# A change to a kernel

A Trainium2 kernel in raw Bass. Each change is traced through the code before it is run; then its result is given, and at the end why.

## The inputs

From the reference program:

~~~python
D_MODEL = 1024
BATCH = 1
SEQ = 512
DEPTH = 2
DEC_BATCH = 8
DEC_SEQ = 4
PAST_LEN = 4096
PAGE_SIZE = 128
N_A_LAYERS = DEPTH // 2
N_B_LAYERS = DEPTH - N_A_LAYERS
CONV_WIDTH = 31
D_FF = 4 * D_MODEL
N_HEADS = 8
QK_NOPE_DIM = 128
QK_ROPE_DIM = 64
V_HEAD_DIM = 128
Q_LORA = 768
KV_LORA = 256
ROPE_BASE = 10000.0
Q_BLOCK = 128
RMS_EPS = 1e-6
LN_EPS = 1e-5
ATTN_SCALE = (QK_NOPE_DIM + QK_ROPE_DIM) ** -0.5
kernel_name = 'yoco_conformer_conv_mla_decoder_step'
_drawn_inputs = setup_inputs
def setup_inputs(seed: int = 0) -> dict:
    key = jax.random.key(seed)
    ks = iter(jax.random.split(key, 40))
    f32 = jnp.float32
    n_pages = PAST_LEN // PAGE_SIZE
    n_used = DEC_BATCH * n_pages
    n_phys = (n_used * 5) // 4
    def nrm(shape, scale):
        return jax.random.normal(next(ks), shape, f32) * scale
    def gain(shape):
        return 1.0 + nrm(shape, 0.05)
    na, nbl = N_A_LAYERS, N_B_LAYERS
    d = D_MODEL
    page_table = jax.random.permutation(next(ks), n_phys)[:n_used].reshape(DEC_BATCH, n_pages).astype(jnp.int32)
    return {
        'x_prompt': nrm((BATCH, SEQ, d), 1.0),
        'x_sample': nrm((DEC_BATCH, DEC_SEQ, d), 1.0),
        'state_conv': nrm((na, DEC_BATCH, CONV_WIDTH - 1, d), 0.5),
        'cache_ckv': nrm((n_phys, PAGE_SIZE, KV_LORA), 1.0),
        'cache_kpe': nrm((n_phys, PAGE_SIZE, QK_ROPE_DIM), 1.0),
        'page_table': page_table,
        'g_mix': gain((DEPTH, d)),
        'g_ffn': gain((DEPTH, d)),
        'w_up': nrm((DEPTH, d, D_FF), d ** -0.5),
        'w_down': nrm((DEPTH, D_FF, d), 0.5 * D_FF ** -0.5),
        'w_pw1': nrm((na, d, 2 * d), d ** -0.5),
        'b_pw1': nrm((na, 2 * d), 0.02),
        'w_dw': nrm((na, CONV_WIDTH, d), CONV_WIDTH ** -0.5),
        'b_dw': nrm((na, d), 0.02),
        'g_cln': gain((na, d)),
        'b_cln': nrm((na, d), 0.02),
        'w_pw2': nrm((na, d, d), d ** -0.5),
        'b_pw2': nrm((na, d), 0.02),
        'g_kv_in': gain((d,)),
        'w_dkv': nrm((d, KV_LORA), d ** -0.5),
        'g_ckv': gain((KV_LORA,)),
        'w_kr': nrm((d, QK_ROPE_DIM), d ** -0.5),
        'w_uk': nrm((KV_LORA, N_HEADS, QK_NOPE_DIM), KV_LORA ** -0.5),
        'w_uv': nrm((KV_LORA, N_HEADS, V_HEAD_DIM), KV_LORA ** -0.5),
        'w_dq': nrm((nbl, d, Q_LORA), d ** -0.5),
        'g_q': gain((nbl, Q_LORA)),
        'w_uq': nrm((nbl, Q_LORA, N_HEADS * QK_NOPE_DIM), Q_LORA ** -0.5),
        'w_qr': nrm((nbl, Q_LORA, N_HEADS * QK_ROPE_DIM), Q_LORA ** -0.5),
        'w_o': nrm((nbl, N_HEADS * V_HEAD_DIM, d), (N_HEADS * V_HEAD_DIM) ** -0.5),
        'g_final': gain((d,)),
    }
def setup_inputs(seed=0):
    import zlib
    import numpy as np
    out = dict(_drawn_inputs(seed))
    spreads = {}
    factors = {'cache_ckv': 2.77,
     'cache_kpe': 5.254,
     'b_pw1': 2.716,
     'b_cln': 4.382,
     'b_pw2': 2.711,
     'g_q': 8.0}
    for name, (base, spread) in spreads.items():
        noise = np.random.default_rng([zlib.crc32(name.encode()), seed]).standard_normal(out[name].shape)
        drawn = base * np.exp(spread * noise) if base else spread * noise
        out[name] = __import__('jax').numpy.asarray(drawn.astype(out[name].dtype))
    for name, factor in factors.items():
        out[name] = (out[name] * factor).astype(out[name].dtype)
    return out
~~~

## The kernel

This version passes the check below. Parts that the changes do not touch are left out, as marked.

~~~python
from contextlib import ExitStack
import concourse.bass as bass
import numpy as np
from concourse import mybir
F32 = mybir.dt.float32
F32R = mybir.dt.float32r
I32 = mybir.dt.int32
ALU = mybir.AluOpType
ACT = mybir.ActivationFunctionType
AX = mybir.AxisListType
P = 128
D = 1024
DC = D // P
NP = 512
NB, NT = 8, 4
NS = NB * NT
T = NP + NS
HALF = T // 2
FF = 4096
FB = FF // D
TAPS = 31
HIST = TAPS - 1
NH = 8
ROPE = 64
QL, KL = 768, 256
QC, KC = QL // P, KL // P
PAST, PAGE = 4096, 128
PAGES = PAST // PAGE
RPC = 8
CK = P * RPC
CPS = PAST // CK
NCH = NB * CPS
KG = 9
SCALE = float((P + ROPE) ** -0.5)
BIG = 3.0e38
RMS_EPS, LN_EPS = 1e-6, 1e-5
ROPE_BASE = 10000.0
VEC, at = {}, 0
for name, n in (("g_mix0", DC), ("g_ffn0", DC), ("g_kv", DC), ("g_mix1", DC), ("g_ffn1", DC), ("g_final", DC),
                ("b_pw1", 2 * DC), ("b_dw", DC), ("g_cln", DC), ("b_cln", DC), ("b_pw2", DC), ("g_ckv", KC),
                ("g_q", QC), ("w_dw", DC * TAPS)):
    VEC[name] = at
    at += n
NVEC = at
CON, at = {}, 0
for name, n in (("ident", P), ("ones", P), ("mask", NP), ("maskn", NB * NS), ("fold", NS)):
    CON[name] = at
    at += n
NCON = at
class Seq:
    def __init__(self, eng, sem, lag=0, n=0):
        self.eng, self.sem, self.n, self.lag, self.term = eng, sem, n - lag, 0, None
    def __call__(self, k=1):
        self.n += k
        if self.term is not None:
            self.eng.wait_ge(self.sem, self.term + self.n)
        elif self.n > 0:
            self.eng.wait_ge(self.sem, self.n)
    def enter(self, i, per):
        self.term, self.start, self.per = i * per, self.n, per
    def leave(self, trips):
        assert self.n - self.start == self.per, (self.n - self.start, self.per)
        self.n, self.term = self.start + self.per * trips, None
class Unit:
    def __init__(self, kind, n, nk, block=None, col=0, c=0):
        self.kind, self.n, self.nk, self.block, self.col, self.c = kind, n, nk, block, col, c
def plan():
    units, blocks = [], []
    def block(name, n, k, cols, dmas=1):
        blocks.append(dict(name=name, n=n, k=k, cols=cols, dmas=dmas, last=None))
        return len(blocks) - 1
    def pairs(kind, count, name=None, key=lambda c: c):
        for c in range(0, count, 2):
            b = block(name or kind, key(c), DC, 2 * P)
            units.extend([Unit(kind, c + j, DC, b, j * P) for j in range(2)])
    def mlp(layer):
        for f in range(FB):
            for kind in ("up", "down"):
                pairs(kind, DC, f"{kind}{layer}", lambda c, f=f: (f, c))
# ... lines 80 to 87 left out
    def project(h):
        if h % 2 == 0:
            units.append(Unit("qr", h // 2, QC, block("qr", h // 2, QC, P), 0))
            block("uq", h, QC, 2 * P)
        units.append(Unit("uq", h, QC, len(blocks) - 1, (h % 2) * P))
    def absorb(h):
        units.extend([Unit("uk", h, 1, c=c) for c in range(KC)])
# ... lines 95 to 108 left out
    for n, b in enumerate(blocks):
        need[n % 2] += 16 * b["dmas"]
        b["landed"] = need[n % 2]
    return units, blocks
def decoder_program(nc, xT, hist, vecs, cons, rope_tab, rows0, page_table, cache_ckv, cache_kpe, w_pw1, w_pw2, w_up, w_down,
                    w_dkv, w_kr, w_dq, w_uq, w_qr, w_ukT, w_uv, w_o,
                    o_y, o_convp, o_convs, o_ckv, o_kpe):
    units, blocks = plan()
    NU = len(units)
# ... lines 118 to 121 left out
    U_AT, U_UVS, U_WO = at_u["qr", 0, 0], at_u["uvs", 0, 0], at_u["wo", 0, 0]
    ML = [U_PW2 + DC, U_WO + DC]
    MB = [units[m].block for m in ML]
    PER = 2 * DC
    LASTF = [m + (FB - 1) * PER for m in ML]
    with ExitStack() as ctx:
        def sb(name, shape, dt=F32, to=ctx):
            return to.enter_context(nc.sbuf_tensor(name, shape, dt))
        def sem(name):
            return ctx.enter_context(nc.semaphore(name))
        x = sb("x", [P, DC, T])
        mh, ml = sb("mh", [P, DC, T], F32R), sb("ml", [P, DC, T], F32R)
        raw = sb("raw", [P, 2, DC * 2 * P])
        wh, wl = sb("wh", [P, 2, D], F32R), sb("wl", [P, 2, D], F32R)
        t0, t1 = sb("t0", [P, T]), sb("t1", [P, T])
# ... lines 137 to 147 left out
        ps = ctx.enter_context(nc.psum_tensor("ps", [P, 8, 512], F32))
# ... lines 149 to 170 left out
        smp_mem = ExitStack()
        nat = sb("nat", [P, 3, RPC * KL], F32, smp_mem)
        kp = sb("kp", [P, 3, RPC * ROPE], F32, smp_mem)
        vs = sb("vs", [P, 2, RPC, 2, KL], F32R, smp_mem)
        kth, ktl = sb("kth", [P, 5, 512], F32R, smp_mem), sb("ktl", [P, 5, 512], F32R, smp_mem)
        ss = sb("ss", [NS, 2, CK + NS], F32, smp_mem)
        slo = sb("slo", [NS, 2, 512], F32, smp_mem)
        slon = sb("slon", [NS, NS], F32, smp_mem)
        pts = sb("pts", [P, RPC + 1, 2, NS], F32R, smp_mem)
        olo, osum = t0[0:2 * NS, 0:KL], t1[0:2 * NS, 0:KL]
        def oc(b, k):
            at = (slice(0, 2 * NS), slice((k % 2) * KL, (k % 2 + 1) * KL))
            return sq[at[0], k // 2, at[1]] if b % 2 == 0 else (acc if k < 2 else rstd)[at]
        osh, osl = sb("osh", [P, KC, NH, NS], F32R, smp_mem), sb("osl", [P, KC, NH, NS], F32R, smp_mem)
        mx, den = sb("mx", [NS, 2, CPS], F32, smp_mem), sb("den", [NS, 2, CPS], F32, smp_mem)
        nmx = sb("nmx", [NS, 2], F32, smp_mem)
        e_m, e_d, e_w, e_t = sb("e_m", [NS, 2], F32, smp_mem), sb("e_d", [NS, CPS], F32, smp_mem), sb("e_w", [NS, CPS], F32, smp_mem), sb("e_t", [NS, CPS], F32, smp_mem)
        wn = sb("wn", [2 * NS, CPS], F32, smp_mem)
        smp_mem.close()
        last_mem = ExitStack()
        xh2, xl2 = sb("xh2", [P, DC, T], F32R, last_mem), sb("xl2", [P, DC, T], F32R, last_mem)
        yo = sb("yo", [P, DC, T], F32, last_mem)
        last_mem.close()
        s_con, s_x, s_hist, s_idx, s_att = (sem(n) for n in ("s_con", "s_x", "s_hist", "s_idx", "s_att"))
        w_in = [sem("w_in0"), sem("w_in1")]
        w_hi, w_lo = sem("w_hi"), sem("w_lo")
        mm, freed = sem("mm"), sem("freed")
        src, hi, lo = sem("src"), sem("hi"), sem("lo")
        sq_src, sq_out, sq_used = sem("sq_src"), sem("sq_out"), sem("sq_used")
        sum_mm, root = sem("sum_mm"), sem("root")
        setup, dve_at, act_at, pool_at = sem("setup"), sem("dve_at"), sem("act_at"), sem("pool_at")
        gate_in, gate = sem("gate_in"), sem("gate")
        u_out, v_out, mean_mm, y_in = sem("u_out"), sem("v_out"), sem("mean_mm"), sem("y_in")
        rot_in, rot = sem("rot_in"), sem("rot")
        vt_mm, vt_hi, vt_lo = sem("vt_mm"), sem("vt_hi"), sem("vt_lo")
        kcopy = sem("kcopy")
        q_hi = sem("q_hi")
        sc_mm, sc_max, pr_exp, pr_out = sem("sc_mm"), sem("sc_max"), sem("pr_exp"), sem("pr_out")
        pt_mm, pt_hi, pt_lo = sem("pt_mm"), sem("pt_hi"), sem("pt_lo")
        pv_mm, pv_hi, pv_lo = sem("pv_mm"), sem("pv_hi"), sem("pv_lo")
        uv_hi = sem("uv_hi")
        c_in = [sem(f"c_in{i}") for i in range(3)]
        vs_hi, vs_lo = sem("vs_hi"), sem("vs_lo")
        kt_mm, kt_hi, kt_lo = sem("kt_mm"), sem("kt_hi"), sem("kt_lo")
        ks_mm, ks_lo, ks_sum, ks_max, ks_exp = (sem(n) for n in ("ks_mm", "ks_lo", "ks_sum", "ks_max", "ks_exp"))
        kn_mm, kn_lo = sem("kn_mm"), sem("kn_lo")
        kp_mm, kp_hi, kp_lo = sem("kp_mm"), sem("kp_hi"), sem("kp_lo")
        ko_mm, ko_lo, ko_sum = sem("ko_mm"), sem("ko_lo"), sem("ko_sum")
        e_diff, e_exp, e_wn, e_dup, e_sum, e_mm, e_hi = (
            sem(n) for n in ("e_diff", "e_exp", "e_wn", "e_dup", "e_sum", "e_mm", "e_hi"))
        y_out, s_out = sem("y_out"), sem("s_out")
        ident = con[:, CON["ident"]:CON["ident"] + P]
        ones = con[:, CON["ones"]:CON["ones"] + P]
        cos, sin = rope[:, 0, :], rope[:, 1, :]
        fold = con[0:2 * NS, CON["fold"]:CON["fold"] + NS]
        def V(name, c=0):
            return vec[:, VEC[name] + c:VEC[name] + c + 1]
        def mask_prompt(i):
            return con[:, CON["mask"] + 384 - P * i:CON["mask"] + 512]
        def kslot(w, g):
            if g % KG < 5:
                return (kth, ktl)[w][:, g % KG, :]
            e = g % KG - 5
            return (wh, wl)[w][:, e // 2, (e % 2) * 512:(e % 2 + 1) * 512]
        def mask_new(b):
            return con[0:NS, CON["maskn"] + NS * b:CON["maskn"] + NS * (b + 1)]
        def halves(ap):
            return ap.rearrange("p (a b) -> p a b", a=2)
        def acc_of(u):
            return ps[:, 2 * (u % 2):2 * (u % 2) + 2, 0:HALF]
        def f32(ap):
            return ap.bitcast(F32)
        RING = (0, 1, 2, 7)
        SUMS, MEAN = ps[:, 6:8, 0:HALF], ps[:, 4:6, 0:HALF]
        POFF = [0, P, 3 * P, 6 * P]
        TOFF = [0, 4 * P, 7 * P, 9 * P]
        TW = [4 * P, 3 * P, 2 * P, P]
        PSN = 2 * P
        def weight(w, u):
            un = units[u]
            return w[:, u % 2, 0:un.nk * P].rearrange("p (c m) -> p c m", c=un.nk)
        def weight_raw(u):
            un = units[u]
            if un.kind == "uk":
                return wuk[:, un.n:un.n + 1, un.c * P:(un.c + 1) * P]
            if un.kind in ("uv", "uvs"):
                return wuv[:, :, un.n, :]
            b = blocks[un.block]
            place = raw[:, un.block % 2, 0:b["k"] * b["cols"]].rearrange("p (c m) -> p c m", c=b["k"])
            return place[:, :, un.col:un.col + P]
        NORMS = [DC, DC, DC, DC, KC, QC, DC, DC]
        PROJ = [([at_u["qr", h // 2, 0]] if h % 2 == 0 else []) + [at_u["uq", h, 0]] for h in range(NH)]
        ABS = [[at_u["uk", h, c] for c in range(KC)] for h in range(NH)]
        block = ctx.enter_context(nc.Block())
        @block.sync
        def _(sp):
            def place_of(n):
                b = blocks[n]
                return raw[:, n % 2, 0:b["k"] * b["cols"]].rearrange("p (c m) -> p c m", c=b["k"])
            def load(n, split=None, f=None):
                b, name, i = blocks[n], blocks[n]["name"], blocks[n]["n"]
                if split is not None:
                    sp.wait_ge(w_lo, split)
                if name == "pw1":
                    parts = [(j * P, w_pw1[:, j * D + i * P:j * D + (i + 1) * P]) for j in range(2)]
                elif name == "kr":
                    parts = [(j * ROPE, w_kr) for j in range(2)]
                elif name[:2] == "up":
                    parts = [(0, w_up[int(name[2])][:, bass.ds(f * D + i[1] * P, 2 * P)])]
                elif name[:4] == "down":
                    parts = [(0, w_down[int(name[4])][bass.ds(f * D, D), i[1] * P:(i[1] + 2) * P])]
                elif name == "dkv":
                    parts = [(0, w_dkv)]
                else:
                    w = dict(pw2=w_pw2, dq=w_dq, uq=w_uq, qr=w_qr, wo=w_o)[name]
                    parts = [(0, w[:, i * P:i * P + b["cols"]])]
                for col, w in parts:
                    sp.dma_start(place_of(n)[:, :, col:col + w.shape[1]],
                                 w.rearrange("(c p) m -> p c m", p=P)).then_inc(w_in[n % 2], 16)
            def split(n):
                return blocks[n - 2]["last"] + 1 if n >= 2 else None
            sp.dma_start(con[:, :], cons).then_inc(s_con, 16)
            sp.dma_start(vec[:, :], vecs).then_inc(s_con, 16)
            sp.dma_start(x[:, :, :], xT).then_inc(s_x, 16)
            load(0)
            load(1)
            sp.dma_start(exs[:, :, :, 0:HIST].rearrange("p c b t -> p (c b) t"),
                         hist.rearrange("p c b t -> p (c b) t")).then_inc(s_hist, 16)
            sp.dma_start(pt[:, :], page_table).then_inc(s_idx, 16)
            sp.dma_start(r0[:, :], rows0).then_inc(s_idx, 16)
            sp.dma_start(wuv[:, :, :, :], w_uv.rearrange("(c p) h v -> p c h v", p=P)).then_inc(s_att, 16)
            for n in range(2, MB[0]):
                load(n, split(n))
            sp.wait_ge(u_out, 2 * DC)
            sp.dma_start(o_convp, ext[:, :, NP:NP + HIST]).then_inc(s_out, 16)
            sp.dma_start(o_convs.rearrange("p c b t -> p (c b) t"),
                         exs[:, :, :, NT:NT + HIST].rearrange("p c b t -> p (c b) t")).then_inc(s_out, 16)
            def mlp(layer):
                with sp.Fori(0, FB - 1) as f:
                    for j in range(DC):
                        load(MB[layer] + j, f * PER + (ML[layer] + 2 * j - 2), f)
                for j in range(DC):
                    n = MB[layer] + (FB - 1) * DC + j
                    load(n, split(n), FB - 1)
            mlp(0)
            sp.wait_ge(s_out, 32)
            sp.dma_start(wuk[:, :, :], w_ukT).then_inc(s_att, 16)
            sp.dma_start(rope[:, :, :], rope_tab).then_inc(s_att, 16)
            for n in range(MB[0] + FB * DC, units[U_WO].block):
                if blocks[n]["name"] == "qr" and blocks[n]["n"] == 0:
                    sp.wait_ge(lo, 5 * DC + FB * DC + 3)
                    sp.dma_start(o_ckv, kv[:, 0:KC, :]).then_inc(s_out, 16)
                    sp.dma_start(o_kpe, kv[0:ROPE, KC, :]).then_inc(s_out, 16)
                load(n, split(n))
            for n in range(units[U_WO].block, MB[1]):
                load(n, split(n))
            mlp(1)
            for c in range(DC):
                sp.wait_ge(y_out, c + 1)
                sp.dma_start(o_y[:, c, :], yo[:, c, :]).then_inc(s_out, 16)
            sp.wait_ge(s_out, 64 + 16 * DC)
        @block.gpsimd
        def _(pool):
            pf = nc.gpsimd
            def low(u, written=None):
                pool.wait_ge(w_hi, u + 1 if written is None else written)
                pf.tensor_tensor(weight(wl, u), weight_raw(u), f32(weight(wh, u)), ALU.subtract).then_inc(w_lo, 1)
            def mlp(layer):
                with pool.Fori(0, FB - 1) as i:
                    for j in range(PER):
                        low(ML[layer] + j, i * PER + (ML[layer] + j + 1))
                for j in range(PER):
                    low(LASTF[layer] + j)
            pool.wait_ge(s_idx, 32)
            for k in range(CPS):
                pf.tensor_scalar(rows[:, :, k], pt[:, :], float(PAGE // RPC), None, ALU.mult).then_inc(pool_at, 1)
            pool.wait_ge(pool_at, CPS)
            for b in range(NB):
                pf.tensor_tensor(rows[:, b, :], rows[:, b, :], r0[:, :], ALU.add).then_inc(pool_at, 1)
            for u in range(ML[0]):
                low(u)
            mlp(0)
            for u in range(LASTF[0] + PER, U_UVS):
                low(u)
            pool.wait_ge(pool_at, CPS + NB)
            pool.wait_ge(freed, U_UVS)
            ck = cache_ckv.rearrange("n (s r) l -> (n s) (r l)", r=RPC)
            kk = cache_kpe.rearrange("n (s r) l -> (n s) (r l)", r=RPC)
            def gather(j):
                if j >= 3:
                    pool.wait_ge(vs_lo, 2 * (j - 2))
                    pool.wait_ge(kt_mm, 5 * (j - 2))
                at = rows[:, j // CPS, j % CPS:j % CPS + 1]
                pf.indirect_dma_start(nat[:, j % 3, :], None, ck, bass.IndirectOffsetOnAxis(ap=at, axis=0)
                                      ).then_inc(c_in[j % 3], 16)
                pf.indirect_dma_start(kp[:, j % 3, :], None, kk, bass.IndirectOffsetOnAxis(ap=at, axis=0)
                                      ).then_inc(c_in[j % 3], 16)
            for j in range(3):
                gather(j)
            for j in range(NCH):
                if j >= 1 and j + 2 < NCH:
                    gather(j + 2)
                n = nat[:, j % 3, :].rearrange("p (r l) -> p r l", r=RPC)
                for half in range(2):
                    pool.wait_ge(vs_hi, 2 * j + half + 1)
                    r = slice(half * RPC // 2, (half + 1) * RPC // 2)
                    pf.tensor_tensor(vs[:, j % 2, r, 1, :], n[:, r, :], f32(vs[:, j % 2, r, 0, :]), ALU.subtract).then_inc(vs_lo, 1)
            for u in range(U_UVS, ML[1]):
                low(u)
            mlp(1)
        @block.scalar
        def _(act):
            af = nc.scalar
            src_, lo_sq, root_in = Seq(act, src), Seq(act, sq_used, 2), Seq(act, sum_mm)
            sq_in, gate_ = Seq(act, sq_src), Seq(act, gate_in)
            own = Seq(act, act_at)
            def high(u, landed=None, over=None):
                un = units[u]
                if un.block is None:
                    act.wait_ge(s_att, 48)
                else:
                    act.wait_ge(w_in[un.block % 2], blocks[un.block]["landed"] if landed is None else landed)
                if u >= 2:
                    act.wait_ge(mm, u - 1 if over is None else over)
                af.activation(weight(wh, u), weight_raw(u), ACT.Copy).then_inc(w_hi, 1)
            def ahead(u):
                if u + 2 < NU and u + 2 not in (U_UVS, U_UVS + 1):
                    high(u + 2)
            def split_hi(dst, a, scale=1.0):
                af.activation(dst, a, ACT.Copy, scale=scale).then_inc(hi, 1)
            nsq = [0]
            def square(a):
                lo_sq()
                af.activation(sq[:, nsq[0] % 2, :], a, ACT.Square).then_inc(sq_out, 1)
                nsq[0] += 1
            def root_of(dim, e=0, to=None):
                root_in()
                af.activation(halves(to or rstd[:, :]), SUMS, ACT.Sqrt, bias=eps[:, e:e + 1],
                              scale=1.0 / dim).then_inc(root, 1)
            def rotate():
                for k in range(4):
                    af.activation(t1[32 * k:32 * k + 32, :], t0[32 * (k ^ 1):32 * (k ^ 1) + 32, :], ACT.Copy).then_inc(rot, 1)
            act.wait_ge(s_con, 32)
            act.wait_ge(setup, 2)
# ... lines 415 to 436 left out
            def new_x(u, dst, g):
                ahead(u)
                c = units[u].n
                act.wait_ge(freed, u + 1)
                split_hi(dst[:, c, :], x[:, c, :], V(g, c))
                square(x[:, c, :])
# ... lines 443 to 445 left out
            def mlp(layer):
                with act.Fori(0, FB - 1) as i:
                    src_.enter(i, DC)
                    for j in range(PER):
                        u2 = ML[layer] + j + 2
                        high(u2, i * (DC // 2 * 16) + blocks[units[u2].block]["landed"], i * PER + (u2 - 1))
                        if j < DC:
                            src_()
                            split_hi(mh[:, j, :], t1[:, :])
                src_.leave(FB - 1)
                for j in range(DC):
                    ahead(LASTF[layer] + j)
                    src_()
                    split_hi(mh[:, j, :], t1[:, :])
# ... lines 460 to 478 left out
            for g in range(2):
                vt_()
                af.activation(vh[:, 2 * g:2 * g + 2, :].rearrange("p a b -> p (a b)"), ps[:, 4 + g, :], ACT.Copy).then_inc(vt_hi, 1)
            vt_()
            af.activation(v_new[:, 0, :], ps[0:NS, 6, 0:KL], ACT.Copy).then_inc(vt_hi, 1)
            act.wait_ge(lo, 5 * DC + FB * DC + 3)
            af.activation(k_new[:, :, 0, :], f32(kh[:, :, NP:T]), ACT.Copy).then_inc(kcopy, 1)
            af.activation(k_new[:, :, 1, :], f32(kl[:, :, NP:T]), ACT.Copy).then_inc(kcopy, 1)
            for c in range(QC):
                ahead(U_DQ + c)
# ... lines 489 to 492 left out
            LO_AT = 5 * DC + FB * DC + 3 + QC
            def project(h):
                for u in PROJ[h]:
                    ahead(u)
                    act.wait_ge(freed, u + 1)
                    if units[u].kind == "qr":
                        rotate()
                        src_()
                        split_hi(xh[:, QC, :], t0[:, :])
                    else:
                        split_hi(xh[:, QC + 1, :], t0[:, :])
                        if h % 2 == 0:
                            act.wait_ge(lo, LO_AT + h + h // 2 + 1)
                            for e in range(2):
                                for part, a in enumerate((xh, xl)):
                                    for half in range(2):
                                        af.activation(
                                            qs[64 * half:64 * half + 64, 2, :, part, NT * (h + e):NT * (h + e + 1)],
                                            f32(a[64 * e:64 * e + 64, QC, NP:T]).rearrange("p (b t) -> p b t", t=NT),
                                            ACT.Copy).then_inc(kcopy, 1)
            def absorb(h):
                for c, u in enumerate(ABS[h]):
                    ahead(u)
                    act.wait_ge(mm, u + 1)
                    bank = 2 * (u % 2)
                    af.activation(qh[:, c, :], ps[:, bank, :], ACT.Copy).then_inc(q_hi, 1)
                    af.activation(qs[:, c, :, 0, NT * h:NT * h + NT], ps[:, bank + 1, 0:NS].rearrange("p (b t) -> p b t", t=NT),
                                  ACT.Copy).then_inc(q_hi, 1)
            max_, pt_, pv_ = Seq(act, sc_max), Seq(act, pt_mm), Seq(act, pv_mm)
            def softmax(i):
                max_()
                p = pr[:, POFF[i]:POFF[i] + P * (i + 1)]
                af.activation(p, p, ACT.Exp, bias=stat[:, 1, i:i + 1], scale=SCALE,
                              accum_out=stat[:, 2, i:i + 1]).then_inc(pr_exp, 1)
# ... lines 527 to 530 left out
            for h in range(NH):
# ... lines 532 to 535 left out
                for j in range(4):
                    pt_()
                    af.activation(pth[:, TOFF[j]:TOFF[j] + TW[j]], ps[:, 4 + j, 0:TW[j]], ACT.Copy).then_inc(pt_hi, 1)
                if h + 1 < NH:
                    absorb(h + 1)
                for c in range(KC):
                    pv_()
                    af.activation(oh[:, c, :], ps[:, 6 + c, :], ACT.Copy).then_inc(pv_hi, 1)
                if h + 1 < NH:
                    softmax(0)
                    softmax(1)
                u = at_u["uv", h, 0]
                ahead(u)
                act.wait_ge(mm, u + 1)
                af.activation(mh[:, h, 0:NP], ps[:, 2 * (u % 2), :], ACT.Copy).then_inc(uv_hi, 1)
                if h + 1 < NH:
                    softmax(2)
                    softmax(3)
            act.wait_ge(freed, U_UVS)
            kt_, ks_, kn_, kp_, ko_ = (Seq(act, s) for s in (kt_mm, ks_mm, kn_mm, kp_mm, ko_mm))
            slo_, olo_, kmax = Seq(act, ks_sum, 2), Seq(act, ko_sum, 1), Seq(act, ks_max)
            ring = [0]
            def keys(j, groups):
                if j >= NCH:
                    return
                for g in groups:
                    n = 5 * j + g
                    if n >= KG:
                        act.wait_ge(ks_mm, 2 * ((n - KG) // 5) + (2 if (n - KG) % 5 > 1 else 1))
                    kt_()
                    af.activation(kslot(0, n), ps[:, RING[ring[0] % 4], :], ACT.Copy).then_inc(kt_hi, 1)
                    ring[0] += 1
            def scores_low(g):
                ks_()
                slo_()
                af.activation(slo[:, g, :], ps[NS:2 * NS, 3 + g, :], ACT.Copy).then_inc(ks_lo, 1)
            def values_high(j, half):
                if half == 0:
                    act.wait_ge(c_in[j % 3], 32 * (j // 3 + 1))
                    if j >= 2:
                        act.wait_ge(ko_mm, j - 1)
                r = slice(half * RPC // 2, (half + 1) * RPC // 2)
                af.activation(vs[:, j % 2, r, 0, :], nat[:, j % 3, :].rearrange("p (r l) -> p r l", r=RPC)[:, r, :], ACT.Copy).then_inc(vs_hi, 1)
            keys(0, range(5))
            for j in range(NCH + 4):
                keys(j + 1, (0, 1))
                if 1 <= j <= NCH:
                    i = j - 1
                    w = CK + NS * (i % CPS == CPS - 1)
                    kmax()
                    af.activation(ss[:, i % 2, 0:w], ss[:, i % 2, 0:w], ACT.Exp, bias=nmx[:, i % 2:i % 2 + 1], scale=SCALE,
                                  accum_out=den[:, (i // CPS) % 2, i % CPS:i % CPS + 1]).then_inc(ks_exp, 1)
                if j > CPS and j % CPS == 1:
                    act.wait_ge(e_diff, j // CPS)
                    af.activation(e_w[:, :], e_d[:, :], ACT.Exp, scale=SCALE).then_inc(e_exp, 1)
                if 2 <= j <= NCH + 1:
                    ko_()
                    olo_()
                    af.activation(olo[:, :], ps[0:2 * NS, 6, 0:KL], ACT.Copy).then_inc(ko_lo, 1)
                if j < NCH:
                    scores_low(0)
                keys(j + 1, (2,))
                if 1 <= j <= NCH:
                    kp_()
                    if j >= 2:
                        act.wait_ge(ko_mm, j - 1)
                    af.activation(pts[:, 0:RPC, 0, :], ps[:, 5, 0:RPC * NS].rearrange("p (r q) -> p r q", q=NS),
                                  ACT.Copy).then_inc(kp_hi, 1)
                    if j % CPS == 0:
                        af.activation(pts[0:NS, RPC, 0, :], ps[0:NS, 5, PSN:PSN + NS], ACT.Copy).then_inc(kp_hi, 1)
                if j < NCH:
                    scores_low(1)
                    if j % CPS == CPS - 1:
                        kn_()
                        af.activation(slon[:, :], ps[NS:2 * NS, RING[ring[0] % 4], 0:NS], ACT.Copy).then_inc(kn_lo, 1)
                        ring[0] += 1
                if j > CPS and j % CPS == 3:
                    act.wait_ge(e_mm, j // CPS)
                    b = j // CPS - 1
                    af.activation(osh[:, :, :, NT * b:NT * b + NT].rearrange("p c h t -> p (c h) t"),
                                  ps[:, RING[ring[0] % 4], 0:KC * NS].rearrange("p (a t) -> p a t", t=NT), ACT.Copy).then_inc(e_hi, 1)
                    ring[0] += 1
                keys(j + 1, (3,))
                keys(j + 1, (4,))
                if j < NCH:
                    values_high(j, 0)
                    values_high(j, 1)
                if j > CPS and j % CPS == 1:
                    act.wait_ge(e_wn, j // CPS)
                    af.activation(wn[NS:2 * NS, :], wn[0:NS, :], ACT.Copy).then_inc(e_dup, 1)
            high(U_UVS)
            high(U_UVS + 1)
            for h in range(NH):
                u = U_UVS + h
                ahead(u)
                act.wait_ge(mm, u + 1)
                af.activation(mh[:, h, NP:T], ps[:, 2 * (u % 2), 0:NS], ACT.Copy).then_inc(uv_hi, 1)
            for c in range(DC):
                new_x(U_WO + c, xh2, "g_ffn1")
# ... lines 635 to 643 left out
        def _(dve):
# ... lines 645 to 647 left out
            def link(ins):
                ins.then_inc(dve_at, 1)
                own()
            nlo = [0]
            def low(dst, a, high, scale=None):
                nlo[0] += 1
                hi_()
                if scale is None:
                    df.tensor_tensor(dst, a, f32(high), ALU.subtract).then_inc(lo, 1)
                else:
                    df.scalar_tensor_tensor(dst, a, scale, f32(high), ALU.mult, ALU.subtract).then_inc(lo, 1)
            def low_done():
                dve.wait_ge(lo, nlo[0])
            def add_square(begin):
                sq_()
                a = sq[:, nsq[0] % 2, :]
                if begin:
                    df.tensor_copy(acc[:, :], a).then_inc(sq_used, 1)
                else:
                    df.tensor_tensor(acc[:, :], acc[:, :], a, ALU.add).then_inc(sq_used, 1)
                nsq[0] += 1
                dve.wait_ge(sq_used, nsq[0])
            def reciprocal(to=None):
                root_()
                r = to or rstd[:, :]
                link(df.reciprocal(r, r))
            def scaled(u, dst):
                dve.wait_ge(mm, u + 1)
                df.tensor_tensor(halves(dst), acc_of(u), halves(rstd[:, :]), ALU.mult).then_inc(freed, 1)
                dve.wait_ge(freed, u + 1)
# ... lines 678 to 721 left out
            def new_x(u, dst, high, g, bias=None):
                c = units[u].n
                dve.wait_ge(mm, u + 1)
                if bias is None:
                    df.tensor_tensor(halves(x[:, c, :]), acc_of(u), halves(x[:, c, :]), ALU.add).then_inc(freed, 1)
                else:
                    df.scalar_tensor_tensor(halves(x[:, c, :]), acc_of(u), V(bias, c), halves(x[:, c, :]), ALU.add, ALU.add).then_inc(freed, 1)
                dve.wait_ge(freed, u + 1)
                low(dst[:, c, :], x[:, c, :], high[:, c, :], V(g, c))
                add_square(c == 0)
# ... lines 732 to 734 left out
            def up(u, j, over=None):
                over = u + 1 if over is None else over
                dve.wait_ge(mm, over)
                df.tensor_tensor(halves(t0[:, :]), acc_of(u), halves(rstd[:, :]), ALU.mult).then_inc(freed, 1)
                dve.wait_ge(freed, over)
                df.scalar_tensor_tensor(t1[:, :], t0[:, :], 0.0, t0[:, :], ALU.max, ALU.mult).then_inc(src, 1)
                low(ml[:, j, :], t1[:, :], mh[:, j, :])
            def down(u, c, over=None):
                dve.wait_ge(mm, u + 1 if over is None else over)
                df.tensor_tensor(halves(x[:, c, :]), acc_of(u), halves(x[:, c, :]), ALU.add).then_inc(freed, 1)
            def mlp(layer):
                with dve.Fori(0, FB - 1) as i:
                    hi_.enter(i, DC)
                    for j in range(DC):
                        up(ML[layer] + j, j, i * PER + (ML[layer] + j + 1))
                    for j in range(DC):
                        down(ML[layer] + DC + j, j, i * PER + (ML[layer] + DC + j + 1))
                hi_.leave(FB - 1)
                nlo[0] += (FB - 2) * DC
                for j in range(DC):
                    up(LASTF[layer] + j, j)
# ... lines 756 to 765 left out
            def turn(dst):
                nrot[0] += 4
                dve.wait_ge(s_att, 48)
                dve.wait_ge(rot, nrot[0])
                df.tensor_tensor(t1[:, :], t1[:, :], sin, ALU.mult).then_inc(dve_at, 1)
                df.tensor_tensor(t0[:, :], t0[:, :], cos, ALU.mult).then_inc(dve_at, 1)
                own(2)
                df.tensor_tensor(dst, t0[:, :], t1[:, :], ALU.add).then_inc(src, 1)
# ... lines 774 to 791 left out
            def project(h):
                for u in PROJ[h]:
                    scaled(u, t0[:, :])
                    if units[u].kind == "qr":
                        turn(t0[:, :])
                        low(xl[:, QC, :], t0[:, :], xh[:, QC, :])
                        low_done()
                    else:
                        low(xl[:, QC + 1, :], t0[:, :], xh[:, QC + 1, :])
                        low_done()
            qhi_ = Seq(dve, q_hi)
            def absorb(h):
                for c, u in enumerate(ABS[h]):
                    bank = 2 * (u % 2)
                    qhi_(2)
                    df.tensor_tensor(ql[:, c, :], ps[:, bank, :], f32(qh[:, c, :]), ALU.subtract)
                    df.tensor_tensor(qs[:, c, :, 1, NT * h:NT * h + NT], ps[:, bank + 1, 0:NS].rearrange("p (b t) -> p b t", t=NT),
                                     f32(qs[:, c, :, 0, NT * h:NT * h + NT]), ALU.subtract).then_inc(freed, 1)
            sc_, exp_, pth_, pvh_ = Seq(dve, sc_mm), Seq(dve, pr_exp), Seq(dve, pt_hi), Seq(dve, pv_hi)
            def prob(i):
                return pr[:, POFF[i]:POFF[i] + P * (i + 1)]
            def maxima(i):
                sc_()
                link(df.tensor_tensor(prob(i), ps[:, 4 + i, 0:P * (i + 1)], mask_prompt(i), ALU.min))
                link(df.tensor_reduce(stat[:, 0, i:i + 1], prob(i), AX.X, ALU.max))
                df.tensor_scalar(stat[:, 1, i:i + 1], stat[:, 0, i:i + 1], -SCALE, None, ALU.mult).then_inc(sc_max, 1)
            def normed(i):
                exp_()
                link(df.reciprocal(stat[:, 3, i:i + 1], stat[:, 2, i:i + 1]))
                df.tensor_scalar(prob(i), prob(i), stat[:, 3, i:i + 1], None, ALU.mult).then_inc(pr_out, 1)
            def softmax(pair):
                for i in pair:
                    maxima(i)
                for i in pair:
                    normed(i)
            nuv = [0]
            def uv(u, dst, high, n):
                nuv[0] += 1
                dve.wait_ge(uv_hi, nuv[0])
                df.tensor_tensor(dst, ps[:, 2 * (u % 2), 0:n], f32(high), ALU.subtract).then_inc(freed, 1)
# ... lines 832 to 855 left out
            def keys(j, groups):
                if j >= NCH:
                    return
                for g in groups:
                    kth_()
                    df.tensor_tensor(kslot(1, 5 * j + g), ps[:, RING[ring[0] % 4], :], f32(kslot(0, 5 * j + g)), ALU.subtract).then_inc(kt_lo, 1)
                    ring[0] += 1
            def scores_whole(j, g):
                ksl_()
                df.tensor_tensor(ss[:, j % 2, g * 512:(g + 1) * 512], ps[0:NS, 3 + g, :], slo[:, g, :], ALU.add).then_inc(ks_sum, 1)
            keys(0, range(5))
            for j in range(NCH + 4):
# ... lines 868 to 882 left out
                if 1 <= j <= NCH:
                    kph_(1 + (j % CPS == 0))
                    df.tensor_tensor(pts[:, 0:RPC, 1, :], ps[:, 5, 0:RPC * NS].rearrange("p (r q) -> p r q", q=NS),
                                     f32(pts[:, 0:RPC, 0, :]), ALU.subtract).then_inc(kp_lo, 1)
                    if j % CPS == 0:
                        df.tensor_tensor(pts[0:NS, RPC, 1, :], ps[0:NS, 5, PSN:PSN + NS], f32(pts[0:NS, RPC, 0, :]), ALU.subtract).then_inc(kp_lo, 1)
                if j < NCH:
                    scores_whole(j, 1)
# ... lines 891 to 945 left out
        def _(pe):
# ... lines 947 to 949 left out
            def begin(u, split=None, free=None):
                pe.wait_ge(w_lo, u + 1 if split is None else split)
                if u >= 2:
                    pe.wait_ge(freed, u - 1 if free is None else free)
            def product(u, ah, al, fresh=False, split=None, free=None, cols=None):
                begin(u, split, free)
# ... lines 956 to 966 left out
            def sums():
                nsum[0] += 1
                pe.wait_ge(sq_used, sum(NORMS[:nsum[0]]))
                root_()
                for h in range(2):
                    m = tf.matmul(ps[:, 6 + h, 0:HALF], ones, acc[:, h * HALF:(h + 1) * HALF], start=True, stop=True)
                m.then_inc(sum_mm, 1)
            def run(u0, n, ah, al, fresh=True):
                for j in range(n):
                    product(u0 + j, ah, al, fresh and j == 0)
                    if j == 0:
                        sums()
            pe.wait_ge(s_con, 32)
            run(0, PER, xh, xl)
            for c in range(DC):
                pe.wait_ge(v_out, c + 1)
                for h in range(2):
                    m = tf.matmul(ps[:, 4 + h, 0:HALF], ones, v[:, c, h * HALF:(h + 1) * HALF], start=(c == 0), stop=(c == DC - 1))
# ... lines 985 to 988 left out
            def mlp(layer, ah, al):
                product(ML[layer], ah, al, True)
                sums()
                for j in range(1, DC):
                    product(ML[layer] + j, ah, al)
                with pe.Fori(0, FB - 1) as i:
                    lo_.enter(i, DC)
                    for j in range(DC):
                        u = ML[layer] + DC + j
                        product(u, mh, ml, j == 0, i * PER + (u + 1), i * PER + (u - 1))
                    for j in range(DC):
                        u = ML[layer] + PER + j
                        product(u, ah, al, False, i * PER + (u + 1), i * PER + (u - 1))
                lo_.leave(FB - 1)
                for j in range(DC):
                    product(LASTF[layer] + DC + j, mh, ml, j == 0)
# ... lines 1005 to 1024 left out
            def project(h):
                for u in PROJ[h]:
                    product(u, xh, xl)
            def absorb(h):
                for u in PROJ[h]:
                    lo_()
                for u in ABS[h]:
                    product(u, xh[:, QC + 1:QC + 2, :], xl[:, QC + 1:QC + 2, :], cols=whole)
            ptl_, pvl_ = Seq(pe, pt_lo), Seq(pe, pv_lo)
            def scores(h, i):
                if i == 0:
                    pe.wait_ge(freed, ABS[h][-1] + 1)
                r = slice(64 * (h % 2), 64 * (h % 2) + 64)
                q, n = slice(i * P, (i + 1) * P), P * (i + 1)
# ... lines 1039 to 1046 left out
            product(PROJ[0][0], xh, xl, True)
            pe.wait_ge(vt_lo, 3)
            sums()
            product(PROJ[0][1], xh, xl)
            absorb(0)
            pe.wait_ge(root, 6)
            for i in range(4):
                scores(0, i)
            for h in range(NH):
                if h + 1 < NH:
                    project(h + 1)
                for j in range(4):
                    pe.wait_ge(pr_out, 4 * h + 4)
                    for i in range(j, 4):
                        m = tf.transpose(ps[:, 4 + j, (i - j) * P:(i - j + 1) * P],
                                         pr[:, POFF[i] + j * P:POFF[i] + (j + 1) * P], ident)
                    m.then_inc(pt_mm, 1)
                if h + 1 < NH:
                    absorb(h + 1)
                pe.wait_ge(pt_lo, 4 * h + 4)
                for c in range(KC):
                    for j in range(4):
                        a = slice(TOFF[j], TOFF[j] + TW[j])
                        out = ps[:, 6 + c, j * P:NP]
                        m_ = slice(c * P, (c + 1) * P)
                        tf.matmul(out, vh[:, j, m_], pth[:, a], start=(j == 0), stop=False)
                        tf.matmul(out, vh[:, j, m_], ptl[:, a], start=False, stop=False)
                        m = tf.matmul(out, vl[:, j, m_], pth[:, a], start=False, stop=(j == 3))
                    m.then_inc(pv_mm, 1)
                if h + 1 < NH:
                    scores(h + 1, 0)
                    scores(h + 1, 1)
                pe.wait_ge(pv_lo, KC * (h + 1))
                product(at_u["uv", h, 0], oh, ol, cols=[(0, slice(0, NP), NP)])
                if h + 1 < NH:
                    scores(h + 1, 2)
                    scores(h + 1, 3)
            pe.wait_ge(freed, U_UVS)
            pe.wait_ge(kcopy, 2 + 8 * NH // 2)
            cin, ring, turned = [0, 0, 0], [0], {}
            tb, sb_, ob = Seq(pe, kt_lo, 4), Seq(pe, ks_sum, 2), Seq(pe, ko_sum, 1)
            def keys(j, groups):
                if j >= NCH:
                    return
                n = nat[:, j % 3, :].rearrange("p (r l) -> p r l", r=RPC)
                for g in groups:
                    if g == 0:
                        pe.wait_ge(c_in[j % 3], 32 * (j // 3 + 1))
                    tb()
                    for q in range(4):
                        a = kp[:, j % 3, 2 * q * ROPE:2 * (q + 1) * ROPE] if g == 4 else n[:, 2 * q + g // 2, (g % 2) * P:(g % 2 + 1) * P]
                        m = tf.transpose(ps[:, RING[ring[0] % 4], q * P:(q + 1) * P], a, ident)
                    m.then_inc(kt_mm, 1)
                    ring[0] += 1
                turned[j] = ring[0]
            def qpart(c, b, rows_=slice(0, P)):
                return qs[rows_, c, b, :, :].rearrange("p a q -> p (a q)")
            def scores_s(j, g):
                b = j // CPS
                if g == 0:
                    pe.wait_ge(kt_lo, turned[j])
                sb_()
                out = ps[0:2 * NS, 3 + g, :]
                r = slice(64 * g, 64 * g + 64)
                for c in range(KC):
                    for w in range(2):
                        tf.matmul(out, qpart(c, b), kslot(w, 5 * j + 2 * g + c), start=(c == 0 and w == 0), stop=False)
                tf.matmul(out, qpart(2, b, r), kslot(0, 5 * j + 4)[r], start=False, stop=False)
                tf.matmul(out, qpart(2, b, r), kslot(1, 5 * j + 4)[r], start=False, stop=True).then_inc(ks_mm, 1)
            def scores_new(b):
                tb()
                out = ps[0:2 * NS, RING[ring[0] % 4], 0:NS]
                ring[0] += 1
                for c in range(3):
                    r = slice(0, P if c < 2 else 64)
                    for hl in range(2):
                        m = tf.matmul(out, qpart(c, b, r), k_new[r, c, hl, :], start=(c == 0 and hl == 0), stop=(c == 2 and hl == 1))
                m.then_inc(kn_mm, 1)
            def folded(b):
                pe.wait_ge(e_sum, b + 1)
                tb()
                for c in range(KC):
                    m = tf.matmul(ps[:, RING[ring[0] % 4], c * NS:(c + 1) * NS], osum[:, c * P:(c + 1) * P], fold, start=True, stop=True)
                m.then_inc(e_mm, 1)
                ring[0] += 1
            def probs_turned(i):
                pe.wait_ge(ks_exp, i + 1)
                if i >= 1:
                    pe.wait_ge(kp_lo, i + i // CPS)
                for r in range(RPC):
                    col = (r % 2) * 512 + (r // 2) * P
                    m = tf.transpose(ps[:, 5, r * NS:(r + 1) * NS], ss[:, i % 2, col:col + P], ident[0:NS, 0:NS])
                if i % CPS == CPS - 1:
                    m = tf.transpose(ps[0:NS, 5, PSN:PSN + NS], ss[:, i % 2, CK:CK + NS], ident[0:NS, 0:NS])
                m.then_inc(kp_mm, 1)
            def values(i):
                last = i % CPS == CPS - 1
                pe.wait_ge(kp_lo, i + 1 + (i + 1) // CPS)
                pe.wait_ge(vs_lo, 2 * (i + 1))
                ob()
                out = ps[0:2 * NS, 6, :]
                for r in range(RPC):
                    m = tf.matmul(out, pts[:, r, :, :].rearrange("p a q -> p (a q)"), vs[:, i % 2, r, :, :].rearrange("p a l -> p (a l)"),
                                  start=(r == 0), stop=(r == RPC - 1 and not last))
                if last:
                    m = tf.matmul(out, pts[0:NS, RPC, :, :].rearrange("p a q -> p (a q)"), v_new[:, :, :].rearrange("p a l -> p (a l)"),
                                  start=False, stop=True)
                m.then_inc(ko_mm, 1)
            keys(0, range(5))
            for j in range(NCH + 4):
                keys(j + 1, (0, 1))
                if j < NCH:
                    scores_s(j, 0)
                keys(j + 1, (2,))
                if 1 <= j <= NCH:
                    probs_turned(j - 1)
                if j < NCH:
                    scores_s(j, 1)
                    if j % CPS == CPS - 1:
                        scores_new(j // CPS)
                if j > CPS and j % CPS == 3:
                    folded(j // CPS - 1)
                keys(j + 1, (3,))
                keys(j + 1, (4,))
                if 1 <= j <= NCH:
                    values(j - 1)
            pe.wait_ge(kt_lo, ring[0])
            for h in range(NH):
                product(U_UVS + h, osh[:, :, h, :], osl[:, :, h, :], cols=[(0, slice(0, NS), NS)])
            pe.wait_ge(freed, U_WO)
            for c in range(DC):
                product(U_WO + c, mh, ml)
            mlp(1, xh2, xl2)
            sums()
def kernel(x_prompt, x_sample, state_conv, cache_ckv, cache_kpe, page_table, g_mix, g_ffn, w_up, w_down,
# ... lines 1182 to 1193 left out
    pos = np.concatenate([np.arange(NP), np.tile(PAST + np.arange(NT), NB)]).astype(np.float32)
    angle = np.tile(inv[:, None] * pos[None, :], (4, 1)).astype(np.float32)
# ... lines 1196 to 1216 left out
    aps = [nc.dram_tensor(k, a.shape, mybir.dt.from_np(a.dtype), kind="ExternalInput").ap() for k, a in ins.items()]
    aps += [nc.dram_tensor(k, s, F32, kind="ExternalOutput").ap() for k, s in outs.items()]
# ... lines 1219 to 1229 left out
~~~

## The check

Each version is built for the chip and then run in the instruction-level simulator with its race detector on. The run must end, and the outputs must be finite and agree with the reference within bounds. A version can fail by a data race, a semaphore race, a deadlock, NaN or inf, wrong values, a read of memory that it has not written, or a refusal by the build. The simulator fills memory that was never written with NaN and refuses most reads of bytes that still belong to an earlier tile.

## Change 1, to the kernel above

~~~diff
--- before.py
+++ after.py
@@ -30,6 +30,7 @@
 CK = P * RPC
 CPS = PAST // CK
 NCH = NB * CPS
+CB = 4
 KG = 9
 SCALE = float((P + ROPE) ** -0.5)
 BIG = 3.0e38
@@ -209,7 +210,7 @@
         pt_mm, pt_hi, pt_lo = sem("pt_mm"), sem("pt_hi"), sem("pt_lo")
         pv_mm, pv_hi, pv_lo = sem("pv_mm"), sem("pv_hi"), sem("pv_lo")
         uv_hi = sem("uv_hi")
-        c_in = [sem(f"c_in{i}") for i in range(3)]
+        c_in = [sem(f"c_in{i}") for i in range(CB)]
         vs_hi, vs_lo = sem("vs_hi"), sem("vs_lo")
         kt_mm, kt_hi, kt_lo = sem("kt_mm"), sem("kt_hi"), sem("kt_lo")
         ks_mm, ks_lo, ks_sum, ks_max, ks_exp = (sem(n) for n in ("ks_mm", "ks_lo", "ks_sum", "ks_max", "ks_exp"))
@@ -227,6 +228,10 @@
             return vec[:, VEC[name] + c:VEC[name] + c + 1]
         def mask_prompt(i):
             return con[:, CON["mask"] + 384 - P * i:CON["mask"] + 512]
+        def latents(j):
+            return nat[:, j % CB, :] if j % CB < CB - 1 else raw[:, 0, :]
+        def rotaries(j):
+            return kp[:, j % CB, :] if j % CB < CB - 1 else raw[:, 1, 0:RPC * ROPE]
         def kslot(w, g):
             if g % KG < 5:
                 return (kth, ktl)[w][:, g % KG, :]
@@ -322,6 +327,8 @@
                     sp.dma_start(o_ckv, kv[:, 0:KC, :]).then_inc(s_out, 16)
                     sp.dma_start(o_kpe, kv[0:ROPE, KC, :]).then_inc(s_out, 16)
                 load(n, split(n))
+            sp.wait_ge(vs_lo, 2 * NCH)
+            sp.wait_ge(kt_mm, 5 * NCH)
             for n in range(units[U_WO].block, MB[1]):
                 load(n, split(n))
             mlp(1)
@@ -357,20 +364,20 @@
             ck = cache_ckv.rearrange("n (s r) l -> (n s) (r l)", r=RPC)
             kk = cache_kpe.rearrange("n (s r) l -> (n s) (r l)", r=RPC)
             def gather(j):
-                if j >= 3:
-                    pool.wait_ge(vs_lo, 2 * (j - 2))
-                    pool.wait_ge(kt_mm, 5 * (j - 2))
+                if j >= CB:
+                    pool.wait_ge(vs_lo, 2 * (j - CB + 1))
+                    pool.wait_ge(kt_mm, 5 * (j - CB + 1))
                 at = rows[:, j // CPS, j % CPS:j % CPS + 1]
-                pf.indirect_dma_start(nat[:, j % 3, :], None, ck, bass.IndirectOffsetOnAxis(ap=at, axis=0)
-                                      ).then_inc(c_in[j % 3], 16)
-                pf.indirect_dma_start(kp[:, j % 3, :], None, kk, bass.IndirectOffsetOnAxis(ap=at, axis=0)
-                                      ).then_inc(c_in[j % 3], 16)
-            for j in range(3):
+                pf.indirect_dma_start(latents(j), None, ck, bass.IndirectOffsetOnAxis(ap=at, axis=0)
+                                      ).then_inc(c_in[j % CB], 16)
+                pf.indirect_dma_start(rotaries(j), None, kk, bass.IndirectOffsetOnAxis(ap=at, axis=0)
+                                      ).then_inc(c_in[j % CB], 16)
+            for j in range(CB - 1):
                 gather(j)
             for j in range(NCH):
-                if j >= 1 and j + 2 < NCH:
-                    gather(j + 2)
-                n = nat[:, j % 3, :].rearrange("p (r l) -> p r l", r=RPC)
+                if j >= 1 and j + CB - 1 < NCH:
+                    gather(j + CB - 1)
+                n = latents(j).rearrange("p (r l) -> p r l", r=RPC)
                 for half in range(2):
                     pool.wait_ge(vs_hi, 2 * j + half + 1)
                     r = slice(half * RPC // 2, (half + 1) * RPC // 2)
@@ -571,11 +578,11 @@
                 af.activation(slo[:, g, :], ps[NS:2 * NS, 3 + g, :], ACT.Copy).then_inc(ks_lo, 1)
             def values_high(j, half):
                 if half == 0:
-                    act.wait_ge(c_in[j % 3], 32 * (j // 3 + 1))
+                    act.wait_ge(c_in[j % CB], 32 * (j // CB + 1))
                     if j >= 2:
                         act.wait_ge(ko_mm, j - 1)
                 r = slice(half * RPC // 2, (half + 1) * RPC // 2)
-                af.activation(vs[:, j % 2, r, 0, :], nat[:, j % 3, :].rearrange("p (r l) -> p r l", r=RPC)[:, r, :], ACT.Copy).then_inc(vs_hi, 1)
+                af.activation(vs[:, j % 2, r, 0, :], latents(j).rearrange("p (r l) -> p r l", r=RPC)[:, r, :], ACT.Copy).then_inc(vs_hi, 1)
             keys(0, range(5))
             for j in range(NCH + 4):
                 keys(j + 1, (0, 1))
@@ -1088,13 +1095,13 @@
             def keys(j, groups):
                 if j >= NCH:
                     return
-                n = nat[:, j % 3, :].rearrange("p (r l) -> p r l", r=RPC)
+                n = latents(j).rearrange("p (r l) -> p r l", r=RPC)
                 for g in groups:
                     if g == 0:
-                        pe.wait_ge(c_in[j % 3], 32 * (j // 3 + 1))
+                        pe.wait_ge(c_in[j % CB], 32 * (j // CB + 1))
                     tb()
                     for q in range(4):
-                        a = kp[:, j % 3, 2 * q * ROPE:2 * (q + 1) * ROPE] if g == 4 else n[:, 2 * q + g // 2, (g % 2) * P:(g % 2 + 1) * P]
+                        a = rotaries(j)[:, 2 * q * ROPE:2 * (q + 1) * ROPE] if g == 4 else n[:, 2 * q + g // 2, (g % 2) * P:(g % 2 + 1) * P]
                         m = tf.transpose(ps[:, RING[ring[0] % 4], q * P:(q + 1) * P], a, ident)
                     m.then_inc(kt_mm, 1)
                     ring[0] += 1
~~~

### Trace

1. The hunks, in order.
   - `CB = 4`: new constant, the ring depth for gathered chunks.
   - `c_in = [... range(CB)]`: four semaphores in place of three.
   - `latents(j)`, `rotaries(j)`: slots 0..2 are `nat`/`kp`, slot 3 is `raw[:, 0, :]` and `raw[:, 1, 0:512]`.
   - Sync: `wait_ge(vs_lo, 2 * NCH)` and `wait_ge(kt_mm, 5 * NCH)` before the loads from `units[U_WO].block` on.
   - Pool `gather`: guard `j >= CB`, thresholds with `j - CB + 1`, destinations and `c_in` by `% CB`; prologue `range(CB - 1)`; loop `gather(j + CB - 1)`; the subtract reads `latents(j)`.
   - Scalar `values_high`: `c_in[j % CB]` at `32 * (j // CB + 1)`, reading `latents(j)`.
   - PE `keys`: the same wait, transposes out of `latents(j)` and `rotaries(j)`.

2. Shapes of the fourth slot. `raw` is `[P, 2, DC * 2 * P]` = [128, 2, 2048] in F32. `latents` needs RPC*KL = 8*256 = 2048 elements, so `raw[:, 0, :]` is an exact fit. `rotaries` needs 8*64 = 512 of the 2048 in the other half. Both are [128, n] SBUF operands with unit step, the shape and dtype of the `nat` and `kp` slices. The indirect DMA, the scalar copy, the GpSimd subtract and the PE transposes take them as before. One semaphore more, out of roughly eighty against the 256 on the core, of which some are reserved, closes the count; no SBUF is added.

3. Could a gather into `raw` overwrite a weight block still being read? Pool passes `pool.wait_ge(freed, U_UVS)` before any gather. The increment of `freed` for unit U_UVS-1 follows its product, and `begin` waits `w_lo` at u+1, so all lows up to there are complete; `low` waits `w_hi`, so the scalar reads are complete too. The `uvs` units read `wuv`, not `raw`. Reads of older weights are ordered before any gather.

4. Could the sync queue put `wo` blocks into `raw` while a chunk lives there? NCH = 8*4 = 32, so the new waits are vs_lo 64 and kt_mm 160. Pool adds two to `vs_lo` per chunk and PE adds five to `kt_mm` per chunk, which are the totals after chunk 31. `vs_lo` follows `vs_hi`, so scalar reads are covered as well. The writes come after every reader of the fourth slot.

5. Does holding back the `wo` loads make a cycle of its own? The first consumer is `high(U_WO)`, reached through `ahead(U_UVS + 6)`, after the scalar chunk loop. Pool's `low` for U_UVS onward also comes after its chunk loop. Earlier `ahead` calls skip U_UVS and U_UVS+1 and reach no further. So nothing in the chunk loops needs a `wo` block, provided those loops finish.

6. Thresholds in `gather`. For j = 4 (slot 0) the wait is vs_lo 2, kt_mm 5: chunk 0 subtracted and transposed. For j = 7 (slot 3) it is vs_lo 8, kt_mm 20: chunk 3 retired. For j = 31 it is vs_lo 56, kt_mm 140: chunk 27 retired. Each names the previous tenant of the slot.

7. Which chunks are gathered? Prologue: `for j in range(CB - 1)` issues 0, 1, 2. Loop: `if j >= 1 and j + CB - 1 < NCH: gather(j + CB - 1)`.
   - j = 0: the guard `j >= 1` is false, nothing is issued.
   - j = 1: `gather(4)`.
   - j = 2: `gather(5)`.
   - j = 15: `gather(18)`.
   - j = 28: `gather(31)`; j = 29 gives 32, stopped by the bound.
   The set is {0, 1, 2} and {4..31}. Is chunk 3 issued anywhere else? `gather` is called only at these two places. Before the change the prologue covered 0..2 and the first loop call was `gather(1 + 2)` = `gather(3)`, so there was no gap. Now chunk 3 is missing.

8. What do the readers of chunk 3 do? Its slot is 3, its semaphore `c_in[3]`. PE in `keys(3, (0, 1))`, called at loop trip j = 2, waits `c_in[3]` at 32*(3//4+1) = 32. Scalar in `values_high(3, 0)` waits the same. So the question is whether any other increment can bring `c_in[3]` to 32 first. Chunks with j % 4 = 3 are 3, 7, 11, ...; the earliest one issued is 7.

9. When is `gather(7)` issued? By pool at its trip j = 4. Before that, trip j = 3 runs `pool.wait_ge(vs_hi, 2 * 3 + 0 + 1)` = 7. The seventh `vs_hi` is the scalar copy of chunk 3, half 0, which stands behind `act.wait_ge(c_in[3], 32)`. Even past that, `gather(7)` waits kt_mm 20, and PE cannot exceed 15 while `keys(3, ...)` is blocked. So `c_in[3]` waits for `gather(7)`, and `gather(7)` waits for chunk 3's readers. This is a closed circle on every schedule.

10. Does everything before it run cleanly? Pool trip 0 needs vs_hi 1 and 2 from chunk 0. Trip 1 issues `gather(4)` with vs_lo 2 and kt_mm 5, both reachable, the latter since PE transposes chunk 0 before its loop. Trip 2 issues `gather(5)` on vs_lo 4, kt_mm 10, met during PE trip 0. PE trip 0 turns chunk 1 and scores chunk 0; trip 1 turns chunk 2 (kt_mm 15); trip 2 stops at the first wait of `keys(3)`. Scalar trip 2 starts with `keys(3, (0, 1))` and its `kt_()` needs a sixteenth `kt_mm`, so it stops there, even before the copy of chunk 2.

11. Correction to step 9: scalar is held by `kt_` at the start of its trip 2, so `values_high(2, 0)` is not reached and pool already stops at trip j = 2, waiting for vs_hi 5. `gather(5)` is issued before that wait; `gather(6)` and `gather(7)` are not. The circle is the same and tighter: PE on `c_in[3]`, scalar on PE, pool on scalar.

12. Is a data race or stale read met earlier? Chunks 4 and 5 go into slots 0 and 1 behind the waits of step 6. Nothing reads `raw` as chunk 3, because the wait on `c_in[3]` precedes the transposes. The `c_in` counts on slots 0 to 2 have one generation at a time: each refill waits on the readers of the previous one. No earlier fault shows.

13. Weighing: the fourth slot fits, its reuse is ordered and the `wo` loads are properly held back. The issue schedule, however, skips chunk 3, with a prologue of CB-1 = 3 against a loop that starts at index 4. PE then waits for ever on a semaphore that no reachable instruction raises, and sync, pool, scalar and vector stall behind it. This is certain on every schedule, so the forecast is a hang.

Verdict before the run: it deadlocks (chance of passing: 2 in 100).

### Result

The version deadlocked.

~~~text
DeadlockException: Deadlock detected!
simulate(): machine quiescent with 11 timeline(s) still parked — deadlock:
  Core 0: ACT waits for PE, PE waits for PL, PL waits for ACT.
  The program has branches, so an instruction said to be still to come may never run.
  Core 0: ACT is stuck at I-2104 (Activation, kernel.py:573): kt_mm (Sem153) is 15 and must be >= 16. PE I-11775 (Matmult, kernel.py:1105) would add 1, but comes 4 instructions after I-11771, where PE is stuck; 144 more instructions would add to it.
  Core 0: PE is stuck at I-11771 (EventSemaphore, just before kernel.py:1105): c_in3 (Sem150) is 0 and must be >= 32. PL I-657 (DMACopy, kernel.py:371) would add 16, but comes 11 instructions after I-638, where PL is stuck; 13 more instructions would add to it.
  Core 0: PL is stuck at I-638 (TensorTensor, kernel.py:384): vs_hi (Sem151) is 4 and must be >= 5. ACT I-2132 (Activation, kernel.py:585) would add 1, but comes 18 instructions after I-2104, where ACT is stuck; 59 more instructions would add to it.
  Core 0: DVE is stuck at I-5704 (Ten
~~~

## Trying a fix

Steps 7, 9 and 11 found it: chunk 3 is never gathered. PE's `c_in3` 0 of 32 is that chunk; ACT's `kt_mm` 15 of 16 and PL's `vs_hi` 4 of 5 are the stalls behind it. The DVE line is cut.

~~~diff
--- before.py
+++ after.py
@@ -373,5 +373,5 @@
                 pf.indirect_dma_start(rotaries(j), None, kk, bass.IndirectOffsetOnAxis(ap=at, axis=0)
                                       ).then_inc(c_in[j % CB], 16)
-            for j in range(CB - 1):
+            for j in range(CB):
                 gather(j)
             for j in range(NCH):
~~~

The prologue then issues chunks 0 to 3 and the loop 4 to 31, each once. Chunk 3 brings `c_in3` to 32, and `gather(7)` waits for its readers. The new risk is that `raw` is now first used as a slot right after `freed` reaches U_UVS; the earlier weight reads are complete there, and the `wo` loads wait for `vs_lo` 64 and `kt_mm` 160. Left-out lines keep a small doubt. Chance of passing: 91 in 100.

The patched version passed the check.

The run confirms that the patch cures the fault: all 32 chunks are issued once, and the check passes with the fourth slot in use from the prologue on; the patched version was not run on a chip. Nothing of the change is given up and no order is added, and no other printed place needs mending. The holds on the `wo` loads passed only together with the rest; no run tested them alone.

## Why change 1 failed

The rule is that prologue and steady loop together issue each chunk once. It comes from the fixed first index of the loop: the guard `j >= 1` makes its first call `gather(CB)`, so the prologue has to cover 0 to CB-1. Before the change, `range(3)` and the first loop call, `gather(3)`, met at the seam.

By the code, the same semaphore waits would hold on a chip, so the failing version would hang there too (not run).

The trace in hindsight. The forecast was right. Step 7 decided it, by listing the gathered set; step 8 tied the missing chunk to `c_in[3]`.

Step 9 is true as a chain of dependences, but the wait it names, for the seventh `vs_hi`, is not where pool stops; step 11 finds the earlier stop. Step 10's "met during PE trip 0" holds for `kt_mm` 10 only: `vs_lo` 4 needs scalar's copy of chunk 1, which comes after `keys(2, (4,))` and so needs PE's trip 1. The outcome is unchanged.

The patched version bears out, in the simulator only, steps 3 to 5 on the reuse of `raw` and the delayed `wo` loads.

To carry over. When a prologue and a steady loop share the issuing into a ring of buffers and its depth or either range changes, list the indices that each issues and check that together they cover every chunk once, at the seam above all.
